# A change to a kernel

A Trainium2 kernel in Tile for eight cores. Each change is traced through the code before it is run; then its result is given, and at the end why.

## The inputs

From the reference program:

~~~python
D_MODEL = 1024
BATCH = 1
SEQ = 256
DEPTH = 2
GRID_W = 64
CTX_LEN = 256
ROPE_BASE = 10000.0
ROPE_DIM = 64
ROPE_FREQS = ROPE_DIM // 4
NORM_EPS = 1e-6
MASK_VALUE = -1e30
DIFF_HEADS = 4
DIFF_DIM = 64
DIFF_VDIM = 2 * DIFF_DIM
DIFF_QBLOCK = 128
HGRN_HEADS = 4
HGRN_DK = 128
HGRN_DV = 128
HGRN_CHUNK = 64
SWA_Q_HEADS = 8
SWA_KV_HEADS = 2
SWA_GROUP = SWA_Q_HEADS // SWA_KV_HEADS
SWA_DIM = 64
WINDOW = 128
SWA_BLOCK = 128
BRANCH_WIDTH = 512
N_BRANCHES = 3
D_FF = 4 * D_MODEL
SPLIT_SIZES = (DIFF_HEADS * 2 * DIFF_DIM, DIFF_HEADS * 2 * DIFF_DIM, DIFF_HEADS * DIFF_VDIM,
               HGRN_HEADS * HGRN_DK, HGRN_HEADS * HGRN_DK, HGRN_HEADS * HGRN_DK,
               HGRN_HEADS * HGRN_DV, HGRN_HEADS * HGRN_DV,
               SWA_Q_HEADS * SWA_DIM, SWA_KV_HEADS * SWA_DIM, SWA_KV_HEADS * SWA_DIM,
               N_BRANCHES * D_MODEL)
IN_WIDTH = sum(SPLIT_SIZES)
F32 = jnp.float32
kernel_name = "hybrid_diffattn_hgrn2_swa_dit"
def setup_float32(seed: int = 0) -> dict:
    key = jax.random.key(0)
    ks = jax.random.split(key, 17)
    def nrm(k, shape, scale):
        return jax.random.normal(k, shape, F32) * scale
    return {
        "x": nrm(ks[0], (BATCH, SEQ, D_MODEL), 1.0),
        "c": nrm(ks[1], (BATCH, D_MODEL), 1.0),
        "ctx": nrm(ks[2], (BATCH, CTX_LEN, D_MODEL), 1.0),
        "c_ctx": nrm(ks[3], (D_MODEL,), 1.0),
        "w_ada": nrm(ks[4], (DEPTH, D_MODEL, 6 * D_MODEL), 0.5 * D_MODEL ** -0.5),
        "b_ada": nrm(ks[5], (DEPTH, 6 * D_MODEL), 0.01),
        "norm_g": 1.0 + nrm(ks[6], (DEPTH, 4, D_MODEL), 0.02),
        "w_in": nrm(ks[7], (DEPTH, D_MODEL, IN_WIDTH), D_MODEL ** -0.5),
        "diff_lambda": nrm(ks[8], (DEPTH, 4, DIFF_DIM), 0.1),
        "diff_subln": 1.0 + nrm(ks[9], (DEPTH, DIFF_VDIM), 0.02),
        "hgrn_lb": nrm(ks[10], (DEPTH, 2, HGRN_HEADS * HGRN_DK), 0.1),
        "hgrn_norm": 1.0 + nrm(ks[11], (DEPTH, HGRN_DV), 0.02),
        "swa_sink": nrm(ks[12], (DEPTH, SWA_Q_HEADS), 0.5),
        "w_branch": nrm(ks[13], (DEPTH, N_BRANCHES, BRANCH_WIDTH, D_MODEL), BRANCH_WIDTH ** -0.5),
        "w_out": nrm(ks[14], (DEPTH, D_MODEL, D_MODEL), D_MODEL ** -0.5),
        "w_mlp_up": nrm(ks[15], (DEPTH, D_MODEL, D_FF), D_MODEL ** -0.5),
        "w_mlp_down": nrm(ks[16], (DEPTH, D_FF, D_MODEL), D_FF ** -0.5),
    }
def setup_float32(seed=0):
    import zlib
    import numpy as np
    out = dict(_drawn_inputs(seed))
    spreads = {}
    factors = {'norm_g': 3.203,
     'diff_lambda': 4.901,
     'diff_subln': 8.0,
     'hgrn_lb': 8.0,
     'hgrn_norm': 8.0,
     'swa_sink': 8.0}
    for name, (base, spread) in spreads.items():
        noise = np.random.default_rng([zlib.crc32(name.encode()), seed]).standard_normal(out[name].shape)
        drawn = base * np.exp(spread * noise) if base else spread * noise
        out[name] = __import__('jax').numpy.asarray(drawn.astype(out[name].dtype))
    for name, factor in factors.items():
        out[name] = (out[name] * factor).astype(out[name].dtype)
    return out
def setup_inputs():
    return {k: jnp.asarray(v).astype(jnp.bfloat16) for k, v in setup_float32(0).items()}
~~~

## The kernel

This version passes the check below. Parts that the changes do not touch are left out, as marked.

~~~python
import math
import numpy as np
import ml_dtypes
import concourse.bass as bass
import concourse.tile as tile
from concourse import mybir
BF = mybir.dt.bfloat16
F32 = mybir.dt.float32
F16 = mybir.dt.float16
U16 = mybir.dt.uint16
ACT = mybir.ActivationFunctionType
OP = mybir.AluOpType
# ... lines 13 to 17 left out
def _consts():
# ... lines 19 to 40 left out
        same = (s // (2 * m)) == (t // (2 * m))
# ... lines 42 to 46 left out
    same = (s // 4) == (t // 4)
# ... lines 48 to 51 left out
    masks.append((same & (s <= t)).astype(np.float32))
    fwd = np.stack(mats + masks, axis=1)
    bwd = fwd[::-1, :, ::-1]
    cdir = np.stack([fwd, bwd]).reshape(2, P, 14 * P)
    cf = ((idx[:, None] % 32 == idx[None, :] % 32) & (idx[:, None] // 64 == idx[None, :] // 64)).astype(np.float32) / 1024
    fl = np.zeros((2, P, 8), np.float32)
    fl[0, :, 0] = 1.0
    fl[1, :, 1] = 1.0
    for d in range(2):
        fl[d, :, 4:8] = [d, 1 - d, 1 - d, d]
    ind = np.zeros((P, 2, 32), np.float32)
    for b_ in range(2):
        ind[idx, b_, 2 * (idx % 16) + b_] = 1.0
    ind = ind.reshape(P, 64)
# ... lines 66 to 71 stand in the diff
        self.t = 0.0
        self.end = 0.0
        self.pe_end = 0.0
    def op(self, eng, cost):
        ready = self.t if eng == "PE" else max(self.t, self.pe_end)
        start = max(self.free[eng], ready)
        self.free[eng] = start + cost
        end = start + cost + 0.15
        self.end = max(self.end, end)
        if eng == "PE":
            self.pe_end = max(self.pe_end, end)
# ... lines 83 to 89 stand in the diff
        self._e, self._c, self._n = eng, clock, name
    def __getattr__(self, nm):
        f = getattr(self._e, nm)
        def call(*a, **k):
            out = k.get("out", a[0] if a else None)
            if out is not None and hasattr(out, "shape"):
                n = 1
                for d in list(out.shape)[1:]:
                    n *= d
                wide = any(getattr(x, "dtype", None) == F32 for x in list(a) + list(k.values()))
                if self._n == "PE":
                    f32 = getattr(k.get("rhs"), "dtype", None) == F32
                    c = max(n, 56) * 0.0005 * (4 if f32 else 1) * (0.5 if out.shape[0] <= 64 else 1)
                elif self._n == "ACT":
                    c = 0.1 + 0.00083 * n + (0.093 if "accum_out" in k else 0) + (1.3 if nm == "preload_act_table_set" else 0)
                else:
                    c = 0.07 + n * (0.00105 if wide else 0.0005)
                self._c.op(self._n, c)
            return f(*a, **k)
        return call
def kernel(tc, ins, outs):
    nc = tc.nc
    G = nc.gpsimd
    clock = Clock()
    V, S, T = Meter(nc.vector, clock, "DVE"), Meter(nc.scalar, clock, "ACT"), Meter(nc.tensor, clock, "PE")
    cbf_d, cdir_d, cf_d, fl_d, ind_d = [nc.inline_tensor(a, name=n) for a, n in zip(_consts(), ("cbf", "cdir", "cff", "cfl", "cind"))]
    pid = nc.sync.partition_id()
    hd = pid // 2
    dr = pid % 2
    kvh = pid // 4
    pool = tc.alloc_tile_pool(name="main", bufs=1) if False else None
    with tc.sbuf_pool(name="w", bufs=1) as wp, tc.sbuf_pool(name="a", bufs=1) as ap, \
            tc.sbuf_pool(name="wk", bufs=2) as kp, tc.sbuf_pool(name="wq", bufs=4) as qp, tc.psum_pool(name="ps", bufs=8) as pp, \
            tc.manual_schedule(engines={mybir.EngineType.PE, mybir.EngineType.Activation, mybir.EngineType.DVE, mybir.EngineType.SP}):
        def ps(dt=F32):
            return pp.tile([128, 512], F32, name="ps", tag="b") if dt == F32 else pp.tile([128, 1024], BF, name="psb", tag="b")
        def bc(a, axis, n):
            a = a.unsqueeze(axis)
            shp = list(a.shape)
            shp[axis] = n
            return a.to_broadcast(shp)
        def dma(out, in_, gate=None):
            r = nc.sync.dma_start(out=out, in_=in_)
            if gate is not None:
                tc.add_manual_dep(r.ins, gate.ins.name, mybir.DependencyInfo(mybir.DependencyClass.Sync, mybir.DependencyReason.DATA), reason="prefetch window")
            return r
        def adma(out, in_):
            return nc.scalar.dma_start(out=out, in_=in_)
        NAT = "natural_log_exp_and_others"
        cb = wp.tile([128, 1280], BF, name="cb")
# ... lines 140 to 161 left out
        def load_win(l, part, w=None, gate=None):
            if w is None:
# ... lines 164 to 173 left out
            for dst, c0, off, n in parts[part]:
                dma(out=dst[:, :, c0:c0 + n], in_=src[:, :, bass.ds(off, n)], gate=gate)
# ... lines 176 to 187 left out
        t1 = ps(BF)
# ... lines 189 to 198 left out
        def ada_cols(ws):
            t = ps()
# ... lines 201 to 207 left out
        def exchange(pairs, **pat):
# ... lines 209 to 214 left out
            clock.free["POOL"] = clock.end = max(clock.free["POOL"], clock.t, clock.end) + 1.6 + nb / 360e3
# ... lines 216 to 219 left out
        def mod_tables(raw, l, ch, n, name):
            sh = wp.tile([128, 8, 2], F32, name=f"sh{name}")
            gs = wp.tile([128, 8, 2], F32, name=f"gs{name}")
            o = l * 48 + ch * 8
            last["mod"] = V.tensor_tensor(out=sh[:], in0=raw[:, 0:8, :], in1=bc(bT[:, o:o + 8], 2, 2), op=OP.add)
            V.tensor_tensor(out=gs[:], in0=raw[:, 8:16, :], in1=bc(bT[:, o + 8:o + 16], 2, 2), op=OP.add)
            g = l * 32 + n * 8
            V.scalar_tensor_tensor(out=gs[:], in0=gs[:], scalar=1.0, in1=bc(gT[:, g:g + 8], 2, 2), op0=OP.add, op1=OP.mult)
            return gs, sh
        mods = {}
        last = {}
# ... lines 231 to 242 left out
        def in_sq(i, eng):
            if eng is S:
# ... lines 245 to 254 left out
        def in_transpose(s):
            tt = []
            for q in range(4):
                t = ps()
# ... lines 259 to 265 left out
        def in_mod(s, tt):
            gs, sh = mods[0, 0]
            for kk in (0, 4, 1, 5, 2, 6, 3, 7):
                src = tt[kk // 2][:, (kk % 2) * 256:(kk % 2) * 256 + 256]
                k = KC[kk]
                if kk >= 4:
                    S.activation(out=h0[s][:, kk, :], in_=src, func=ACT.Identity, scale=gs[:, k, s:s + 1], bias=sh[:, k, s:s + 1])
                else:
                    V.tensor_scalar(out=h0[s][:, kk, :], in0=src, scalar1=gs[:, k, s:s + 1], scalar2=sh[:, k, s:s + 1], op0=OP.mult, op1=OP.add)
# ... lines 275 to 283 left out
        t1 = ps(BF)
# ... lines 285 to 294 left out
        load_win(0, 1, win[0], gate=gate0)
# ... lines 296 to 300 left out
        def load_mlp(l, gate=None):
            up = wp.tile([128, 8, 512], BF, name="up")
            dn = wp.tile([128, 4, 1024], BF, name="dn")
            dma(out=up[:], in_=ins["w_mlp_up"][l, :, bass.ds(pid * 512, 512)].rearrange("(k p) f -> p k f", p=128), gate=gate)
            dma(out=dn[:], in_=ins["w_mlp_down"][l, bass.ds(pid * 512, 512), :].rearrange("(k p) f -> p k f", p=128), gate=gate)
            return up, dn
        def load_merge(l):
            wb = wp.tile([128, 12, 1024], BF, name="wb", tag="wb")
            wo = wp.tile([128, 8, 1024], BF, name="wo", tag="wo")
            def part(js, gate=None):
                for j in js:
                    if j < 3:
                        dma(out=wb[:, 4 * j:4 * j + 4, :], in_=ins["w_branch"][l, j].rearrange("(k p) f -> p k f", p=128), gate=gate)
                    else:
                        q = j - 3
                        dma(out=wo[:, 4 * q:4 * q + 4, :], in_=ins["w_out"][l, q * 512:(q + 1) * 512].rearrange("(k p) f -> p k f", p=128), gate=gate)
            return wb, wo, part
        lamr = ap.tile([128, 2, 4, 64], BF, name="lamr", tag="gs")
        dma(out=lamr[:].rearrange("p l v d -> p (l v d)"), in_=ins["diff_lambda"].rearrange("l v d -> (l v d)").partition_broadcast(128))
        sink = wp.tile([128, 2], BF, name="sink")
        lbr = wp.tile([128, 2, 128], BF, name="lbr")
        for l in range(2):
            dma(out=sink[:, l:l + 1], in_=ins["swa_sink"][l, bass.ds(pid, 1)].partition_broadcast(128))
            dma(out=lbr[:, l, :], in_=ins["hgrn_lb"][l, bass.ds(dr, 1), bass.ds(hd * 128, 128)].rearrange("o f -> (o f)").partition_broadcast(128))
        wad0 = [ap.tile([128, 4, 512], BF, name=f"wad0{q}", tag=f"snd{q}") for q in range(2)]
        wad1 = [ap.tile([128, 4, 512], BF, name=f"wad1{q}", tag=f"hTb{q}") for q in range(2)]
        wad2 = [ap.tile([128, 4, 256], BF, name=f"wad2{q}", tag=f"at{q}") for q in range(2)]
        for w, l, off in ((wad0, 0, pid * 512 + 2048), (wad1, 1, pid * 768)):
            for q in range(2):
                dma(out=w[q][:], in_=ins["w_ada"][l, q * 512:(q + 1) * 512, bass.ds(off, 512)].rearrange("(k p) f -> p k f", p=128))
        for q in range(2):
            dma(out=wad2[q][:], in_=ins["w_ada"][1, q * 512:(q + 1) * 512, bass.ds(pid * 768 + 512, 256)].rearrange("(k p) f -> p k f", p=128))
        for h in range(2):
            for q, nm in enumerate(("ctx", "x")):
                dma(out=xs[q * 64 + h * 32:q * 64 + h * 32 + 32, :], in_=ins[nm][0, bass.ds(pid * 32, 32), h * 512:(h + 1) * 512])
        dma(out=cf[:], in_=cf_d[:, :])
        dma(out=eb[:], in_=ind_d.rearrange("p (b m) -> p b m", b=2))
# ... lines 338 to 344 stand in the diff
        lams = wp.tile([128, 4], F32, name="lams")
        lame = wp.tile([128, 4], F32, name="lame")
        sgn = wp.tile([128, 2], F32, name="sgn")
        lbd = wp.tile([128, 128], F32, name="lbd")
        lb1 = wp.tile([128, 128], F32, name="lb1")
        olb1 = wp.tile([128, 128], F32, name="olb1")
        ysc = wp.tile([128, 4], F32, name="ysc")
        def scalars():
            V.tensor_copy(out=sinkf[:], in_=sink[:])
            gdone["sink"] = clock.end
            for l in range(2):
                V.tensor_tensor(out=lamp[:, l], in0=lamr[:, l, 0::2, :], in1=lamr[:, l, 1::2, :], op=OP.mult)
            V.tensor_reduce(out=lams[:], in_=lamp[:].rearrange("p l v d -> p (l v) d"), axis=AX.X, op=OP.add)
            S.activation(out=lame[:], in_=lams[:], func=ACT.Exp)
            yield
            for l in range(2):
                li = 0.8 - 0.6 * math.exp(-0.3 * l)
# ... lines 362 to 364 left out
            gdone["sgn"] = clock.end
            yield
        def bounds():
# ... lines 368 to 373 left out
            gdone["lb"] = clock.end
        def readout_scales():
            t = ps(BF)
            T.transpose(out=t[:, 0:68], in_=pr2[:], identity=ident[0:68, 0:68])
            V.tensor_copy(out=gT[:, 64:68], in_=t[:, 64:68])
            for l in range(2):
                li = 0.8 - 0.6 * math.exp(-0.3 * l)
                V.tensor_scalar(out=ysc[:, 2 * l:2 * l + 1], in0=gT[:, 64 + l:65 + l], scalar1=0.5 * (1.0 - li), scalar2=None, op0=OP.mult)
                V.tensor_scalar(out=ysc[:, 2 * l + 1:2 * l + 2], in0=gT[:, 66 + l:67 + l], scalar1=0.25, scalar2=None, op0=OP.mult)
            gdone["ysc"] = clock.end
        xr = ap.tile([128, 512], F32, name="xr")
        ROWS = {(0, 1): slice(0, 128), (0,): slice(0, 64), (1,): slice(64, 128)}
        def stats_of(sg):
            R = ROWS[sg]
            st = kp.tile([128, 4], F32, name=f"st{sg[-1]}")
# ... lines 389 to 391 left out
        def residual(sg, y, g2, st, norm=True):
# ... lines 393 to 401 left out
            t = ps()[R]
            T.matmul(t[:, 0:1], lhsT=pair(R), rhs=st[R, 0:1], start=True, stop=True)
            r = kp.tile([128, 4], F32, name=f"rstd{q}")[R]
            if norm:
# ... lines 406 to 409 left out
                t2 = ps()[R]
# ... lines 411 to 413 left out
            r2 = kp.tile([128, 1], F32, name=f"r2{q}")
# ... lines 415 to 425 left out
        def exchange_h(sg, xb, r2, gs_sh, tag):
            R = ROWS[sg]
            P = 64 * len(sg)
            gs, sh = gs_sh
            dg = kp.tile([128, 128], BF, name=f"dg{sg[0]}")
            V.tensor_scalar(out=dg[R, R], in0=ident[R, R], scalar1=r2[R, :], scalar2=None, op0=OP.mult)
            t = ps()
# ... lines 433 to 442 left out
            def mul(q, e):
                V.tensor_tensor(out=tmp[q][:, 2 * e:2 * e + 2], in0=tv[:, 2 * e:2 * e + 2, sg.index(q)], in1=pj(gs, e, q), op=OP.mult)
            def add(q, e):
                last["h"] = V.tensor_tensor(out=mine[q][:, 2 * e:2 * e + 2], in0=tmp[q][:, 2 * e:2 * e + 2], in1=pj(sh, e, q), op=OP.add)
# ... lines 447 to 455 left out
        def ada_rest():
# ... lines 457 to 460 left out
            last["ada"] = V.tensor_copy(out=m1[:], in_=ada_cols(tiles_of(wad1, 4) + tiles_of(wad2, 2))[:, 0:12])
# ... lines 462 to 470 left out
        def mod_rest(l, n):
# ... lines 472 to 475 left out
            gq = kp.tile([128, 8, ns], F32, name="gq_")
            V.tensor_tensor(out=gq[:], in0=chunk(l, ch)[:, :, sg[0]:2], in1=bc(bT[:, o:o + 8], 2, ns), op=OP.add)
            gb = kp.tile([128, 8, ns, 32], BF, name="gb")
# ... lines 479 to 481 left out
            t = ps()
# ... lines 483 to 498 left out
        gdone = {}
        streams = []
        def spawn(g, prio, delay=0.0):
            streams.append([max(clock.t, clock.end) + delay, prio, g, False])
        def chain(*gens):
            for g in gens:
                yield from g
        def mixer(l, hs, post):
# ... lines 507 to 509 left out
            NQ = 4 - i0
# ... lines 511 to 525 left out
            gs = ap.tile([128, 8, 3, NQ * 16], BF, name="gs", tag="gs")
            gr = ap.tile([128, 8, 3, NQ * 16], BF, name="gr", tag="gr")
# ... lines 528 to 535 left out
            def mark(k):
                done[k] = max(clock.t, clock.end)
            def need(*keys):
                both = lambda: {**gdone, **done}
                while not all(k in both() for k in keys):
                    yield BLOCK
                d = both()
                clock.t = max([clock.t] + [d[k] for k in keys])
            def projT(c0, sg, w=wT, width=128):
                t = ps()
# ... lines 546 to 550 left out
            def z_proj(q):
                t = ps()
# ... lines 553 to 556 left out
            def z_chain(sg):
# ... lines 558 to 573 left out
                for q in sg:
# ... lines 575 to 578 left out
                        kr = ap.tile([128, 512], F32, name="kr")
                        S.activation(out=u[:, sl], in_=u[:, sl], func=ACT.Ln, bias=1.0)
                        S.activation(out=kr[:, sl], in_=zf[:, sl], func=ACT.Exp, scale=-1.0)
                        V.tensor_tensor(out=nf[:, sl], in0=L1[:, sl], in1=u[:, sl], op=OP.subtract)
                        V.tensor_tensor(out=v3(kn[:, sl]), in0=v3(kr[:, sl]), in1=bc(olb1[:], 1, 2), op=OP.mult)
                    mark(("z", q))
                yield
            def kn_T(sg):
                t = ps(BF)
                o = sg[0] * 256
                n = len(sg) * 256
                for i in range(n // 128):
                    T.transpose(out=t[:, i * 128:(i + 1) * 128], in_=kn[:, o + i * 128:o + (i + 1) * 128], identity=ident)
                V.tensor_copy(out=kTt[:, o:o + n], in_=t[:, 0:n])
                mark("kT")
                yield
            def sigmoid(t, n, nm):
                c_ = kp.tile([128, 256], F32, name="sgc")
                V.tensor_scalar(out=c_[:, 0:n], in0=t[:, 0:n], scalar1=-80.0, scalar2=None, op0=OP.max)
                S.activation(out=c_[:, 0:n], in_=c_[:, 0:n], func=ACT.Exp, scale=-1.0)
                S.activation(out=c_[:, 0:n], in_=c_[:, 0:n], func=ACT.Ln, bias=1.0)
                return c_
            def hq_proj():
                t = projT(256, qs)
                tq = ap.tile([128, 512], F32, name="tq", tag="kr")
                if full:
                    yield from need(("z", 0), ("z", 1))
                    S.activation(out=tq[:, 0:nq], in_=t[:, 0:nq], func=ACT.Tanh, scale=0.5)
                    V.scalar_tensor_tensor(out=qh[:, 0:nq], in0=tq[:, 0:nq], scalar=1.0, in1=t[:, 0:nq], op0=OP.add, op1=OP.mult)
                else:
                    c_ = sigmoid(t, nq, "q")
                    yield
                    S.activation(out=tq[:, 0:nq], in_=c_[:, 0:nq], func=ACT.Exp, scale=-1.0)
                    V.scalar_tensor_tensor(out=qh[:, 0:nq], in0=tq[:, 0:nq], scalar=2.0, in1=t[:, 0:nq], op0=OP.mult, op1=OP.mult)
                mark("qh")
                yield
            def rotary(raw, c0, sg, scale, key):
# ... lines 616 to 620 left out
                if 1 in sg:
                    lo = o + n - 256
                    t2 = ps()
                    T.matmul(t2[:, 0:256], lhsT=swapm, rhs=raw[:, lo:lo + 256], start=True, stop=True)
                    rs = kp.tile([128, 256], BF, name="rs")
                    rc = kp.tile([128, 256], BF, name="rc")
                    V.tensor_tensor(out=rc[:], in0=raw[:, lo:lo + 256], in1=cosT, op=OP.mult)
                    V.tensor_tensor(out=rs[:], in0=t2[:, 0:256], in1=sinT, op=OP.mult)
                    V.tensor_tensor(out=raw[:, lo:lo + 256], in0=rc[:], in1=rs[:], op=OP.add)
                for q in sg:
                    mark((key, q))
                yield
            def values(sg, which=("hv", "dv", "sv")):
                for c0, w, nm in ((128, 128, "hv"), (256, 128, "dv"), (384, 64, "sv")):
                    t = ps()
                    i_ = [2 * q + e for q in sg for e in range(2)]
                    for kk in range(8):
# ... lines 638 to 648 stand in the diff
                    i = i0 + n_
                    for k in range(8):
                        T.matmul(t[:, n_ * 64:(n_ + 1) * 64], lhsT=hs[i // 2][:, k, i % 2::2], rhs=wN[:, KC[k], 448:512], start=k == 0, stop=k == 7)
                gt_ = ap.tile([128, 256], F32, name="gt_")
                m = nq // 2
                yo = Y[:, :, 320:384]
                f3 = lambda a: a.rearrange("p (i f) -> p i f", f=64)
                if full:
                    S.activation(out=gt_[:, 0:m], in_=t[:, 0:m], func=ACT.Tanh, scale=0.5)
                    V.scalar_tensor_tensor(out=yo, in0=f3(gt_[:, 0:m]), scalar=1.0, in1=f3(t[:, 0:m]), op0=OP.add, op1=OP.mult)
                else:
                    c_ = sigmoid(t, m, "g")
                    yield
                    S.activation(out=gt_[:, 0:m], in_=c_[:, 0:m], func=ACT.Exp, scale=-1.0)
                    V.scalar_tensor_tensor(out=yo, in0=f3(gt_[:, 0:m]), scalar=2.0, in1=f3(t[:, 0:m]), op0=OP.mult, op1=OP.mult)
                mark("g")
                yield
            def m_gate(j):
                t = ps()
                for q in qs:
                    o = (q - qs[0]) * 256
# ... lines 670 to 676 stand in the diff
                    last["proj"] = S.activation(out=go, in_=v4(t[:, 0:nq]), func=ACT.Tanh, scale=0.5)
                else:
# ... lines 679 to 690 stand in the diff
                    merge_w[1][2]((4,), gate=last["proj"])
                mark("sent")
                print("VT sent", l, clock.end)
                yield
            def decay(w):
                t = ps()
                for n_ in range(NQ):
                    i = i0 + n_
                    T.matmul(t[:, n_ * 128:(n_ + 1) * 128], lhsT=nf[:, i * 128:(i + 1) * 128], rhs=cd[:, w, :], start=True, stop=True)
                return t
            def states():
                yield from need(("z", 0), ("z", 1), ("hv", 0), ("hv", 1))
                t = ps()
                T.matmul(t[:], lhsT=cd[:, 1, :], rhs=nf[:], start=True, stop=True)
                tt_ = ps()
# ... lines 706 to 708 left out
                al = kp.tile([128, 4], F32, name="al")
# ... lines 710 to 713 left out
                gk = ps()
# ... lines 715 to 727 left out
                yield
                V.scalar_tensor_tensor(out=sc[:], in0=sg[:, 1, :], scalar=al[:, 0:1], in1=sc[:], op0=OP.mult, op1=OP.add)
                V.scalar_tensor_tensor(out=St[:, 2, :], in0=sc[:], scalar=al[:, 3:4], in1=s2[:, 0, :], op0=OP.mult, op1=OP.add)
                V.scalar_tensor_tensor(out=St[:, 3, :], in0=sc[:], scalar=al[:, 2:3], in1=s2[:, 1, :], op0=OP.mult, op1=OP.add)
                mark("St")
                yield
            def qdecay():
                yield from need(("z", 1), "qh")
                t = decay(0)
                S.activation(out=qd[:, 0:nq], in_=t[:, 0:nq], func=ACT.Exp)
                yield
                V.tensor_tensor(out=qd[:, 0:nq], in0=qd[:, 0:nq], in1=qh[:, 0:nq], op=OP.mult)
                mark("qd")
                yield
            def level(lev):
                yield from need(("z", 1), "qh", "kT")
                t = decay(2 + lev)
                e = kp.tile([128, 512], BF, name="e")
                S.activation(out=e[:, 0:nq], in_=t[:, 0:nq], func=ACT.Exp)
                e2 = e
                if lev == 5:
                    e2 = ap.tile([128, 512], BF, name="e2")
                    S.activation(out=e2[:, 0:nq], in_=t[:, 0:nq], func=ACT.Exp, scale=-1.0)
                yield
                xq = kp.tile([128, 512], BF, name="xq")
                xk = kp.tile([128, 512], BF, name="xk")
                V.tensor_tensor(out=xq[:, 0:nq], in0=e[:, 0:nq], in1=qh[:, 0:nq], op=OP.mult)
                V.tensor_tensor(out=xk[:, 0:nq], in0=e2[:, 0:nq], in1=kq, op=OP.mult)
                yield
                g = ps()
                for n_ in range(NQ):
                    sl = slice(n_ * 128, (n_ + 1) * 128)
                    T.matmul(g[:, sl], lhsT=xk[:, sl], rhs=xq[:, sl], start=True, stop=True)
                yield
                V.copy_predicated(out=Am[:, 0:nq].rearrange("p (i f) -> p i f", f=128), mask=bc(cd[:, 8 + lev, :].bitcast(U16), 1, NQ), data=g[:, 0:nq].rearrange("p (i f) -> p i f", f=128))
                mark(("lev", lev))
                yield
            def hgrn_out(q):
                t = ps()
                for e in range(2):
                    n_ = 2 * (q - qs[0]) + e
                    for c in range(2):
                        o0 = ((q - qs[0]) * 2 + c) * 128 + e
# ... lines 771 to 776 left out
                last["y"] = S.activation(out=Y[:, n_:n_ + 2, 128:256], in_=t[:, 0:256].rearrange("p (i f) -> p i f", f=128), func=ACT.Copy, scale=0.5)
            def attn(n_, m):
# ... lines 779 to 781 left out
                yield from need(("q", i // 2), *[("k", q) for q in ks])
                pr = slice(m * 64, m * 64 + 64)
                t = ps()
# ... lines 785 to 789 left out
                nm = qp.tile([128, 1], F32, name="nm")
                sm = qp.tile([128, 1], F32, name="sm")
                rc = qp.tile([128, 1], F32, name="rc_")
# ... lines 793 to 795 left out
                else:
                    yield from need("sink")
                    mx = qp.tile([128, 1], F32, name="mx")
# ... lines 799 to 801 left out
                pb = qp.tile([128, 512], BF, name="pb")
                S.activation(out=pb[:, 0:nk], in_=t[:, 0:nk], func=ACT.Exp, bias=nm[:], accum_out=sm[:])
                if m == 1:
                    se = qp.tile([128, 1], F32, name="se")
                    S.activation(out=se[:], in_=sinkf[:, l:l + 1], func=ACT.Exp, bias=nm[:])
                yield
                if m == 0:
                    yield from need("sgn")
# ... lines 810 to 814 left out
                tp = ps(BF)
# ... lines 816 to 818 left out
                pT = qp.tile([128, 512], BF, name="pT")
                V.tensor_copy(out=pT[:, 0:nk], in_=tp[:, 0:nk])
                yield from need(*[("dv" if m == 0 else "sv", q) for q in ks])
                yield
                o = ps()
                dv = 128 if m == 0 else 64
                vc = 128 if m == 0 else 256
                for kt in range(nk // 128):
                    T.matmul(o[:, 0:dv], lhsT=pT[:, kt * 128:(kt + 1) * 128], rhs=Vt[:, kt, vc:vc + dv], start=kt == 0, stop=kt == nk // 128 - 1)
                yield
                yc = 0 if m == 0 else 256
                S.activation(out=Y[:, n_, yc:yc + dv], in_=o[:, 0:dv], func=ACT.Copy, scale=rc[:])
                mark(("a", n_, m))
                yield
            def finish():
                yield from need("g", "sent", "St", "qd", *[("lev", v) for v in range(6)], *[("a", n_, m) for n_ in range(NQ) for m in range(2)])
                print("VT fin", l, clock.t)
                for q in reversed(qs):
                    hgrn_out(q)
                alltoall([(Yrt[32 * (q - qs[0]):32 * (q - qs[0]) + 32], Y[:, 2 * (q - qs[0]):2 * (q - qs[0]) + 2, :]) for q in reversed(qs)], "R (S t) b f -> S (t b) R f")
# ... lines 839 to 844 stand in the diff
            def wait_seg(q):
                while q not in hs:
                    yield BLOCK
                clock.t = max(clock.t, hs["t", q])
            if full:
                at0 = lambda t, g, p: streams.append([t, p, g, False])
                at0(13.0, z_chain((0, 1)), 0)
                at0(14.0, hq_proj(), 1)
                at0(14.5, chain(need(("z", 0), ("z", 1)), kn_T((0, 1))), 0)
# ... lines 854 to 860 stand in the diff
                    at0(17.0, chain(*gs_), 1)
                for i in range(4):
                    at0(17.0, chain(*at_[i::4]), 2)
                at0(30.0, finish(), 0)
                return
            on = lambda q, *g: chain(wait_seg(q), *g)
# ... lines 867 to 874 stand in the diff
            spawn(chain(level(1), level(4), qdecay()), 3)
            spawn(chain(level(2), level(5)), 3)
            spawn(states(), 1)
            for g in at_:
                spawn(g, 1)
# ... lines 880 to 885 stand in the diff
            t = ps()
            for b in range(2):
                for h in range(4):
                    o = (b * 4 + h) * nt
                    for c in range(2):
                        T.matmul(t[:, o:o + nt], lhsT=Yr[:, 2 * h + c, b * 128:(b + 1) * 128], rhs=idn, start=c == 0, stop=c == 1)
            t2 = ps()
            for b in range(2):
                for h in range(4):
                    o = (b * 4 + h) * nt
                    for c in range(2):
                        T.matmul(t2[c * 64:(c + 1) * 64, o:o + nt], lhsT=Yr[:, 2 * h + c, 256 + 64 * b:320 + 64 * b], rhs=idn, start=True, stop=True)
            yT = ap.tile([128, 12, nt], BF, name="yT")
            yv = yT[:].rearrange("p k t -> p (k t)")
            got = V.tensor_scalar(out=yv[:, 2 * n4:3 * n4], in0=t2[:, 0:n4], scalar1=0.5, scalar2=None, op0=OP.mult)
            mlp_w[l] = load_mlp(l, gate=got)
            if l == 0:
                win[1] = load_win(1, 0, gate=got)
                load_win(1, 1, win[1], gate=got)
            sq = ap.tile([128, 512], BF, name="msq", tag="kTt")
            ssq = (ps(), ps())
# ... lines 907 to 915 left out
            gtmp = ap.tile([128, 256], BF, name="gtmp")
            gv = gr[:].rearrange("p r j t -> p (r j) t")
            mg = {j: ap.tile([128, 512], BF, name=f"mg{j}", tag=("kn", "nhi", "qd")[j]) for j in range(3)}
            def branch(j, c0, c1):
                z = ps()
                for ct in range(c0, c1):
                    for k in range(4):
                        T.matmul(z[:, ct * nt:(ct + 1) * nt], lhsT=wb[:, 4 * j + k, ct * 128:(ct + 1) * 128], rhs=yT[:, 4 * j + k, :], start=k == 0, stop=k == 3)
                return z
            def gated(j, z, c0, c1):
                a = dict(scalar=1.0, op0=OP.add) if l == 0 else dict(scalar=2.0, op0=OP.mult)
                c3 = lambda v: v.rearrange("p (c t) -> p c t", t=nt)
                V.scalar_tensor_tensor(out=c3(mg[j][:, c0 * nt:c1 * nt]), in0=gv[:, 8 * j + c0:8 * j + c1, :], in1=c3(z[:, c0 * nt:c1 * nt]), op1=OP.mult, **a)
# ... lines 929 to 937 stand in the diff
            V.scalar_tensor_tensor(out=yv[:, n4:2 * n4], in0=t[:, n4:2 * n4], scalar=ysc[:, 2 * l + 1:2 * l + 2], in1=gtmp[:, 0:n4], op0=OP.mult, op1=OP.mult)
            gated(2, z2, 0, 8)
            yield
            z0 = branch(0, 0, 8)
            gated(0, z0, 0, 8)
            acc(0, 2, 0, 8)
            yield
            y = ps()
            zs = [branch(1, 0, 4), branch(1, 4, 8)]
            for v, z in enumerate(zs):
                gated(1, z, 4 * v, 4 * v + 4)
                acc(1, 0, 4 * v, 4 * v + 4)
                for k in range(4 * v, 4 * v + 4):
                    for si, q in enumerate(sg):
                        for h in range(2):
                            r0 = q * 64 + h * 32
                            T.matmul(y[r0:r0 + 32, :], lhsT=mg[1][:, k * nt + si * 32:k * nt + si * 32 + 32], rhs=wo[:, k, h * 512:(h + 1) * 512], start=k == 0, stop=k == 7)
            yield y
        def mlp(l, q, h):
            up, dn = mlp_w[l]
            at = ap.tile([128, 4, 256], BF, name=f"at{q}")
            tu = [ps() for _ in range(2)]
            for kk in range(8):
# ... lines 961 to 967 stand in the diff
                V.tensor_tensor(out=at[:, 2 * e:2 * e + 2].rearrange("p f t -> p (f t)"), in0=rl[:], in1=rl[:], op=OP.mult)
# ... lines 969 to 974 stand in the diff
                    for f in range(4):
                        T.matmul(t[:], lhsT=at[:, f, b::2], rhs=dn[:, f, h_ * 512:(h_ + 1) * 512], start=f == 0, stop=f == 3)
                    if b == 0:
# ... lines 978 to 985 stand in the diff
            for h_ in range(2):
                for b in range(2):
                    r0 = q * 64 + h_ * 32
                    T.matmul(y[r0:r0 + 32, :], lhsT=eb[:, b, :], rhs=rec[:, h_, b, :], start=b == 0, stop=b == 1)
# ... lines 990 to 998 stand in the diff
            if l == 0:
                G.tensor_copy(out=xr[:], in_=xs[:])
            st = stats_of(sg)
            o = []
            yield from run(merge(l, sg, Yr, gr), o)
            while (l, 0) not in G2 or (l, 1) not in mods:
                yield BLOCK
            yield from run(residual(sg, o[-1], G2[l, 0], st), o)
            xb, r2, update = o[-1]
            h = exchange_h(sg, xb, r2, mods[l, 1], "hTb")
# ... lines 1009 to 1014 stand in the diff
            yield
        def post2(l, q, h, st):
            o = []
            yield from run(mlp(l, q, h), o, stop=True)
            while (l, 1) not in G2:
                yield BLOCK
            if l == 0:
                while (1, 0) not in mods or "lb" not in gdone:
                    yield BLOCK
# ... lines 1024 to 1031 stand in the diff
                else:
                    merge_w[1] = load_merge(1)
                    merge_w[1][2]((2, 0, 1, 3), gate=last["h"])
            else:
                yield from run(residual((q,), o[-1], G2[l, 1], st, norm=False), o)
                xb = o[-1][0]
                fin = wp.tile([64, 8, 512], BF, name="fin", tag="wT")
                gather([(fin[h_ * 32:h_ * 32 + 32], xb[64 + h_ * 32:64 + h_ * 32 + 32, :]) for h_ in range(2)])
                for h_, e in ((0, nc.sync), (1, nc.scalar)):
                    e.dma_start(out=outs[0][0, :, h_ * 512:(h_ + 1) * 512].rearrange("(r t) f -> t r f", t=32), in_=fin[h_ * 32:h_ * 32 + 32, :, :])
            yield
        def aux():
            readout_scales()
            yield
# ... lines 1046 to 1051 stand in the diff
            bounds()
            yield
            yield from mod_rest(1, 0)
            mod_cols(1, 2)
            yield from mod_rest(1, 2)
        clock.free.update(PE=13.0, ACT=14.0, DVE=14.0, POOL=10.0)
        mixer(0, {0: h0[0][:], 1: h0[1][:]}, post)
        while streams:
            runnable = [e for e in streams if not e[3]]
            assert runnable
            now = clock.free["PE"]
            e = min(runnable, key=lambda e: (max(e[0], now), e[1], e[0]))
            clock.t = e[0]
            try:
                e[3] = clock.step(e[2]) is BLOCK
                e[0] = clock.t
# ... lines 1068 to 1071 left out
            if not e[3] or ended:
                for o in streams:
                    if o is not e:
                        o[3] = False
~~~

## The check

Each version is built for the chip and then run in the instruction-level simulator with its race detector on. The run must end, and the outputs must be finite and agree with the reference within bounds. A version can fail by a data race, a semaphore race, a deadlock, NaN or inf, wrong values, a read of memory that it has not written, or a refusal by the build. The simulator fills memory that was never written with NaN and refuses most reads of bytes that still belong to an earlier tile. Tile gives a tile its slot at its first write; tiles of one tag take their slots in the order in which the code first writes them, while other ready work may be reordered; a deadlock over slots is found when the kernel is built. The race detector takes semaphore waits and drains, with what follows from them, as order. Queue order serves between TensorE's matmuls and transposes, except in the row-tile case below; on another engine it does not order a compute instruction's write after an earlier compute instruction's read, whatever the distance. It also counts as data races, when nothing orders them, two engines on one PSUM bank and 32-partition quadrant, reads included; two matmuls from different row tiles of one tiling mode into one bank and quadrant; and two Pool instructions in which different Q7 cores both read or both write the same 16 partitions, the cores being counted from each operand's start partition. A wait on an engine's compute instruction covers its earlier compute instructions. Most reads of SBUF or PSUM bytes last written under another tensor's name are refused, padding included.

## Change 1, to the kernel above

~~~diff
--- before.py
+++ after.py
@@ -66,6 +66,7 @@
     b = lambda a: np.ascontiguousarray(a).astype(ml_dtypes.bfloat16)
     return b(cbf), np.ascontiguousarray(cdir).astype(np.float16), np.ascontiguousarray(cf), np.ascontiguousarray(fl), b(ind)
 BLOCK = object()
+NOWAIT = object()
 class Clock:
     def __init__(self):
         self.free = {"PE": 0.0, "ACT": 0.0, "DVE": 0.0, "POOL": 0.0}
@@ -83,7 +84,8 @@
     def step(self, g):
         self.end, self.pe_end = self.t, 0.0
         v = next(g)
-        self.t = max(self.t, self.end)
+        if v is not NOWAIT:
+            self.t = max(self.t, self.end)
         return v
 class Meter:
     def __init__(self, eng, clock, name):
@@ -338,7 +340,7 @@
         dma(out=pr2[64:66, :], in_=ins["diff_subln"][:, :])
         dma(out=pr2[66:68, :], in_=ins["hgrn_norm"][:, :])
         merge_w = {0: load_merge(0)}
-        merge_w[0][2]((2,))
+        merge_w[0][2]((2, 0, 1))
         mlp_w = {}
         sinkf = wp.tile([128, 2], F32, name="sinkf")
         lamp = ap.tile([128, 2, 2, 64], F32, name="lamp", tag="gr")
@@ -638,11 +640,11 @@
                         for n_, i in enumerate(i_):
                             T.matmul(t[:, n_ * w:(n_ + 1) * w], lhsT=hs[i // 2][:, kk, (i % 2) * 128:(i % 2) * 128 + 128], rhs=wN[:, KC[kk], c0:c0 + w], start=kk == 0 and n_ == 0, stop=kk == 7 and i == i_[-1])
                         if kk == 3:
-                            yield
+                            yield NOWAIT
                     S.activation(out=Vt[:, i_[0]:i_[-1] + 1, c0 - 128:c0 - 128 + w], in_=t[:, 0:len(i_) * w].rearrange("p (i f) -> p i f", f=w), func=ACT.Copy)
                     for q in sg:
                         mark((nm, q))
-                    yield
+                    yield NOWAIT
             def g_gate():
                 t = ps()
                 for n_ in range(NQ):
@@ -670,7 +672,7 @@
                     for k in range(8):
                         T.matmul(t[:, o:o + 256], lhsT=wT[:, KC[k], 384 + 128 * j:512 + 128 * j], rhs=hs[q][:, k, :], start=k == 0, stop=k == 7)
                     if q == 0:
-                        yield
+                        yield NOWAIT
                 go = gs[:, :, j, :].rearrange("p s (i t) -> p i s t", t=32)
                 v4 = lambda a: a.rearrange("p (i s t) -> p i s t", s=8, t=32)
                 if full:
@@ -679,12 +681,14 @@
                     c_ = sigmoid(t, nq, "m")
                     yield
                     last["proj"] = S.activation(out=go, in_=v4(c_[:, 0:nq]), func=ACT.Exp, scale=-1.0)
-                yield
+                mark(("m", j))
+                yield NOWAIT
             def m_send():
+                yield from need(("m", 0), ("m", 1), ("m", 2))
                 alltoall([(gr[:].rearrange("p r j t -> p r (j t)"), gs[:].rearrange("p s j t -> p (s j t)"))], "R p (S f) -> S p R f")
                 if full:
                     yield from ada_rest()
-                    merge_w[0][2]((0, 1, 3, 4), gate=last["ada"])
+                    merge_w[0][2]((3, 4), gate=last["ada"])
                 else:
                     while 1 not in merge_w:
                         yield BLOCK
@@ -839,6 +843,7 @@
                 spawn(post(l, qs, Yrt, gr), 0)
                 if full:
                     spawn(aux(), 1)
+                    spawn(aux2(), 4, 24.0)
                     S.preload_act_table_set(NAT)
                 yield
             at_ = [attn(n_, m) for n_ in reversed(range(NQ)) for m in range(2)]
@@ -854,7 +859,7 @@
                 at0(15.0, rotary(rawk, 128, (0, 1), 1.0, "k"), 1)
                 at0(16.0, rotary(rawq, 0, (0, 1), 0.125, "q"), 1)
                 at0(19.0, values((0, 1)), 3)
-                at0(23.0, chain(m_gate(0), m_gate(1), m_gate(2), m_send()), 2)
+                at0(23.0, chain(m_gate(0), m_gate(1), m_gate(2), m_send()), 1)
                 at0(24.0, g_gate(), 3)
                 at0(23.0, scalars(), 3)
                 for i, gs_ in enumerate(((level(0), level(3)), (states(), level(1), level(4)), (level(2), level(5), qdecay()))):
@@ -867,8 +872,8 @@
             spawn(on(1, z_chain((1,)), kn_T((1,))), 0)
             spawn(on(1, hq_proj()), 1)
             spawn(on(1, rotary(rawk, 128, (1,), 1.0, "k"), rotary(rawq, 0, (1,), 0.125, "q"), values((1,))), 2)
-            spawn(on(1, m_gate(0), m_gate(1), m_gate(2), m_send()), 5)
-            spawn(on(1, g_gate()), 6)
+            spawn(on(1, m_gate(0), m_gate(1), m_gate(2), m_send()), 2)
+            spawn(on(1, g_gate()), 3)
             spawn(on(0, z_chain((0,))), 0)
             spawn(on(0, rotary(rawk, 128, (0,), 1.0, "k"), values((0,))), 0)
             spawn(chain(level(0), level(3)), 3)
@@ -880,6 +885,8 @@
             spawn(finish(), 0)
         def merge(l, sg, Yr, gr):
             wb, wo, _ = merge_w[l]
+            while "ysc" not in gdone:
+                yield BLOCK
             nt = 32 * len(sg)
             idn = ident[0:nt, 0:nt]
             n4 = 4 * nt
@@ -929,9 +936,6 @@
             def acc(a, b_, c0, c1):
                 sl = slice(c0 * nt, c1 * nt)
                 V.tensor_tensor(out=mg[a][:, sl], in0=mg[a][:, sl], in1=mg[b_][:, sl], op=OP.add)
-            yield
-            while "ysc" not in gdone:
-                yield BLOCK
             z2 = branch(2, 0, 8)
             V.scalar_tensor_tensor(out=yv[:, 0:n4], in0=t[:, 0:n4], scalar=ysc[:, 2 * l:2 * l + 1], in1=rs_[:, 0:n4], op0=OP.mult, op1=OP.mult)
             V.tensor_tensor(out=gtmp[:, 0:n4], in0=rs_[:, n4:2 * n4], in1=t2[:, n4:2 * n4], op=OP.mult)
@@ -961,7 +965,7 @@
                 for f in range(4):
                     T.matmul(tu[f // 2][:, (f % 2) * 256:(f % 2) * 256 + 256], lhsT=up[:, KC[kk], f * 128:(f + 1) * 128], rhs=h[:, kk, :], start=kk == 0 and f % 2 == 0, stop=kk == 7 and f % 2 == 1)
                 if kk == 3:
-                    yield
+                    yield NOWAIT
             for e in range(2):
                 rl = kp.tile([128, 512], BF, name="rl")
                 S.activation(out=rl[:], in_=tu[e][:], func=ACT.Relu)
@@ -969,6 +973,7 @@
             yield
             rec = ap.tile([128, 2, 2, 512], BF, name=f"rec{q}", tag=f"hTa{q}")
             snd = ap.tile([128, 2, 2, 512], BF, name=f"snd{q}", tag=f"snd{q}")
+            te = 0.0
             for h_ in range(2):
                 for b in range(2):
                     t = ps()
@@ -978,8 +983,10 @@
                         V.tensor_copy(out=snd[:, h_, b, :], in_=t[:])
                     else:
                         last["snd"] = S.activation(out=snd[:, h_, b, :], in_=t[:], func=ACT.Copy)
+                    te = max(te, clock.end)
                     if not (h_ == 1 and b == 1):
-                        yield
+                        yield NOWAIT
+            clock.t = te
             alltoall([(rec[:, h_], snd[:, h_]) for h_ in range(2)], "R (S t) b f -> S (R t) b f")
             yield
             y = ps()
@@ -990,9 +997,9 @@
             yield y
         def run(g, out, stop=False):
             for v in g:
-                if v is not None and v is not BLOCK:
+                if v is not None and v is not BLOCK and v is not NOWAIT:
                     out.append(v)
-                yield v if v is BLOCK else None
+                yield v if v is BLOCK or v is NOWAIT else None
         h1 = {}
         flags = set()
         def post(l, sg, Yr, gr):
@@ -1009,6 +1016,7 @@
             if l == 0:
                 load_win(1, 2, win[1], gate=last["h"])
                 load_win(1, 3, win[1], gate=last["h"])
+            print("VT h", l, clock.end)
             update()
             for q in reversed(sg):
                 spawn(post2(l, q, h[q], stats_of((q,))), 0 if q == 1 else 1, 0.0 if q == 1 else 2.0)
@@ -1024,8 +1032,8 @@
                 yield from run(residual((q,), o[-1], G2[l, 1], st), o)
                 xb, r2, update = o[-1]
                 h1.update(exchange_h((q,), xb, r2, mods[1, 0], "hTa"))
-                h1["t", q] = clock.end
                 print("VT h1", q, clock.end)
+                h1["t", q] = clock.end + (3.0 if q == 0 else 0.0)
                 if q == 1:
                     update()
                     mixer(1, h1, post)
@@ -1046,6 +1054,7 @@
             yield from mod_rest(0, 0)
             mod_cols(0, 2)
             yield
+        def aux2():
             yield from mod_rest(0, 2)
             mod_cols(1, 0)
             yield
~~~

### Trace

1. The diff in order:
   - A `NOWAIT` sentinel: `Clock.step` then leaves `self.t` unchanged.
   - `merge_w[0][2]((2, 0, 1))`: two more `wb` loads go early on SP, and `m_send` loads only `(3, 4)`.
   - `values`: both yields become `NOWAIT`.
   - `m_gate`: both outer yields become `NOWAIT`, with a new mark `("m", j)`. `m_send` needs the three marks.
   - `aux2()` is split off `aux` and spawned with priority 4 and delay 24.0.
   - The layer 0 gate chain goes from priority 2 to 1. The layer 1 gates go from 5 and 6 to 2 and 3.
   - `merge`: the "ysc" wait moves to the top.
   - `mlp`: `NOWAIT` yields and `te`. `run` passes `NOWAIT` through.
   - `h1["t", q]` gains 3.0 for q = 0, and prints move.

2. Plumbing. Does a sentinel leak as a result? `run` appends only if `v is not NOWAIT`, and `chain` and `on` use `yield from`. `te` starts at 0.0 and takes `max(te, clock.end)`; `clock.end` is reset to at least `self.t` each step, so `clock.t = te` never goes back. This closes.

3. `wb` early. `load_merge(0)` makes one `wb` tile, whose first write was already the `(2,)` part; parts 0 and 1 write other columns `4*j:4*j+4` of it. No slot is newly awaited. The parts for layer 0 still total {2, 0, 1} and {3, 4}, so `wo` is written before use. Closes.

4. `merge`. The "ysc" wait now stands before `t = ps()`, so it holds no PSUM bank. "ysc" is marked by `readout_scales()`, the first act of `aux()`, a separate stream. Nothing here can block it.

5. `aux2`. It fills `G2[0, 1]` and `mods[1, 0]`, which `post2` polls with BLOCK. `aux2` is a stream with a finite start time, so `assert runnable` is met while it is pending. The polling streams may hold `y`, one bank each for q = 0 and 1, out of 8. No cycle is visible in the printed part.

6. The gate chain in layer 0, with real keys. The loop picks the minimum of `(max(e[0], now), e[1], e[0])`. The entries are:
   - `at0(23.0, chain(m_gate(0), m_gate(1), m_gate(2), m_send()), 1)`
   - `at0(23.0, scalars(), 3)`

   While `now` is below 23.0 both have first key 23.0, and the chain wins by priority 1 against 3. The first trip runs `m_gate(0)` for q = 0: eight matmuls of 256 columns, about 1.02 on the PE clock, then `yield NOWAIT`. So `clock.t` stays 23.0 and `e[0]` stays 23.0, while `now` is about 24 or later.

7. Can `scalars()` get in between? The chain's key is now `(now, 1, 23.0)`, that of `scalars()` is `(now, 3, 23.0)`. Streams of priority 0 or 1 may come between, but priority 3 cannot while the chain is runnable. In the `full` path `m_gate` has only the q = 0 yield and the final one, both `NOWAIT`; the `yield` after `sigmoid` belongs to the other path. Nothing there yields BLOCK. The second trip emits the Tanh into `gs` for j = 0, the middle trips do j = 1, and the last emits Tanh for j = 2. The next resume enters `m_send`. Its `need` finds all three marks, so it does not yield, and `alltoall` is emitted in that step. Therefore all three writes of `gs` and the `alltoall` into `gr` are emitted before the first step of `scalars()`.

   Before the change the plain yields moved `e[0]` to the end of the work, past `now`, and the chain then left room for priority 3 streams.

8. Does that emission order matter? The tags say so, in the pool "a" with `bufs=1`:
   - `lamr = ap.tile([128, 2, 4, 64], BF, name="lamr", tag="gs")`
   - `gs = ap.tile([128, 8, 3, NQ * 16], BF, name="gs", tag="gs")`
   - `lamp = ap.tile([128, 2, 2, 64], F32, name="lamp", tag="gr")`
   - `gr = ap.tile([128, 8, 3, NQ * 16], BF, name="gr", tag="gr")`

   `lamr` is written first, by an early DMA, and read only in `scalars()`: `V.tensor_tensor(out=lamp[:, l], in0=lamr[:, l, 0::2, :], in1=lamr[:, l, 1::2, :], op=OP.mult)`. That instruction is also the first write of `lamp`. A slot goes to a tile at its first write, in the order in which the code writes tiles of one tag.

9. Tag "gs": `lamr`, then `gs`. The Tanh of `m_gate(0)` waits until `lamr` is released, which needs the multiply in `scalars()`. Tag "gr": in the new order `gr` is written first, by `alltoall`, and `lamp` second. So the multiply waits until `gr` is released. `gr` is written from `gs`, and its last readers are `gated(...)` in `merge`, through `gv`.

10. Following the waits: Tanh into `gs` waits for the multiply that reads `lamr`. The multiply waits for the slot of `gr`. `gr` is released only after the `alltoall` and the merge. The `alltoall` reads `gs`, so it waits for the Tanh. The circle closes with no timing in it. A second circle runs through `need("sink")` and `need("sgn")`: attention needs the results of `scalars()`, `finish` needs attention, and `merge` needs `finish` before it releases `gr`.

11. Could another line open it? An unprinted earlier write of `gr` would only put `gr` ahead of `lamp` again. Engine choice does not help: the slot rule follows code order, and the remaining edges are true data dependences. Tile handles semaphores and slots for whatever order it is given, and that order is the circular one.

12. Remaining place: layer 1 gates. `sgc` in `kp` has two slots and could be held by `hq_proj`, `m_gate` and `g_gate` at once; whether the clock lets all three open depends on unprinted lines of `z_chain`. A possible fault only, and of the same kind.

13. Weighing: step 10 holds on every schedule and concerns layer 0, before any output. The forecast is a deadlock over the slots of tags "gs" and "gr", found when the kernel is built.

Verdict before the run: it deadlocks (chance of passing: 6 in 100).

### Result

The version deadlocked.

~~~text
concourse.bass_interp.DeadlockException: Deadlock detected!
Tile gs_336 (needed by I-487, InstActivation from kernel.py::110) is waiting for a slot of tag 'gs' (without tag= or offset=, a tile's tag is its name) of pool 'a' (bufs=1); all of that tag's slots are held by lamr_279.
Tile ps_690 (needed by I-691, InstMatmult from kernel.py::110) is waiting for a slot of tag 'b' of pool 'ps' (bufs=8); all of that tag's slots are held by ps_470, ps_488, ps_506, ps_579, ps_584, ps_659, ps_665, ps_673.
If the tiles on a line above must be live at the same time, raise bufs= for their tag or give some of them another tag.
Core 0, ins I-505, InstActivation from kernel.py::110 deadlocked waiting for instruction I-487, InstActivation from kernel.py::110 to start in instruction I-505
Core 0, ins I-523, InstActivation from kernel.py::110 deadlocked waiting for instruction I-505, InstActivation from kernel.py::110 to start in instruction I-523
Core 0, ins I-526, InstRemoteDMABroadcastHostgenTriggerAnt from kernel.py::213 deadlocked waiting for instruction I-523, InstActivation from kernel.py::110 to complete in instruction I-526
Core 0, ins I-526, InstRemoteDMABroadcastHostgenTriggerAnt from kernel.py::213 deadlocked waiting for instruction I-505, InstActivation from kernel.py::110 to complete in instruction I-526
Core 0, ins I-527, InstRemoteWaitInc from kernel.py::215 deadlocked waiting for instruction I-526, InstRemoteDMABroadcastHostgenTriggerAnt from kernel.py::213 to complete in instruction I-527
Core 0, ins I-642, InstRemoteDMABroadcastHostgenTriggerAnt from kernel.py::211 deadlocked waiting for instruction I-527, InstRemoteWaitInc from kernel.py::215 to start in instruction I-642
Core 0, ins I-643, InstRegisterAlu from kernel.py::211 deadlocked waiting for instruction I-526, InstRemoteDMABroadcastHostgenTriggerAnt from kernel.py::213 to start in instruction I-643
[cut]
~~~

## Trying a fix

Steps 7 to 10 found it: I-487 is the Tanh waiting for gs_336's slot, held by lamr_279. I-505 and I-523 queue behind it, and exchange I-526 waits for them. The multiply in `scalars()` must be emitted first; priority 0 at the same 23.0 fixes that order.

~~~diff
--- before.py
+++ after.py
@@ -862,5 +862,5 @@
                 at0(23.0, chain(m_gate(0), m_gate(1), m_gate(2), m_send()), 1)
                 at0(24.0, g_gate(), 3)
-                at0(23.0, scalars(), 3)
+                at0(23.0, scalars(), 0)
                 for i, gs_ in enumerate(((level(0), level(3)), (states(), level(1), level(4)), (level(2), level(5), qdecay()))):
                     at0(17.0, chain(*gs_), 1)
~~~

Both streams have first key max(23.0, now), so priority 0 beats 1 on every clock. The first step of `scalars()` then writes and reads `lamp` and reads `lamr` before any gate Tanh or exchange, which frees both slots. No tile or byte is added. What remains is a second fault: eight PSUM banks under the new NOWAIT order, or three open `sgc` tiles in layer 1 over two slots. Both look less likely than not. Chance of passing: 77 in 100.

The patched version deadlocked.

~~~text
concourse.bass_interp.DeadlockException: Deadlock detected!
Tile e_2202 (needed by I-2203, InstActivation from kernel.py::110) is waiting for a slot of tag 'e' (without tag= or offset=, a tile's tag is its name) of pool 'wk' (bufs=2); all of that tag's slots are held by e_1960, e_2172.
If the tiles on a line above must be live at the same time, raise bufs= for their tag or give some of them another tag.
Core 0, ins I-2204, InstActivation from kernel.py::110 deadlocked waiting for instruction I-2203, InstActivation from kernel.py::110 to start in instruction I-2204
Core 0, ins I-2205, InstActivation from kernel.py::110 deadlocked waiting for instruction I-2204, InstActivation from kernel.py::110 to start in instruction I-2205
Core 0, ins I-2215, InstActivation from kernels/tile_own_d42fb
~~~

### A second try, on top of the first

The first fault is gone: no line names `gs`, `lamr` or `gr`. One that it hid shows. I-2203 is the Exp into e_2202; e_1960 and e_2172 hold both `e` slots. Three chains run levels, and each `level` yields between its Exp and the multiplies that read `e`. So three can be open over `bufs=2`. A release emitted after I-2203 can sit on DVE behind work that needs ACT, where I-2204 and I-2205 queue. The numbers point to layer 1, likely: there the change put the gates at priority 2, ahead of the levels' 3. A repair must let a level open only when fewer than two are open; `xq` and `xk` need that until the matmuls. A count in `level` serves both layers and costs no bytes. `sgc` has the same slip in layer 1, so `g_gate` waits for "qh".

~~~diff
--- before.py
+++ after.py
@@ -744,6 +744,10 @@
                 mark("qd")
                 yield
+            live = [0]
             def level(lev):
                 yield from need(("z", 1), "qh", "kT")
+                while live[0] > 1:
+                    yield BLOCK
+                live[0] += 1
                 t = decay(2 + lev)
                 e = kp.tile([128, 512], BF, name="e")
@@ -763,4 +767,5 @@
                     sl = slice(n_ * 128, (n_ + 1) * 128)
                     T.matmul(g[:, sl], lhsT=xk[:, sl], rhs=xq[:, sl], start=True, stop=True)
+                live[0] -= 1
                 yield
                 V.copy_predicated(out=Am[:, 0:nq].rearrange("p (i f) -> p i f", f=128), mask=bc(cd[:, 8 + lev, :].bitcast(U16), 1, NQ), data=g[:, 0:nq].rearrange("p (i f) -> p i f", f=128))
@@ -874,5 +879,5 @@
             spawn(on(1, rotary(rawk, 128, (1,), 1.0, "k"), rotary(rawq, 0, (1,), 0.125, "q"), values((1,))), 2)
             spawn(on(1, m_gate(0), m_gate(1), m_gate(2), m_send()), 2)
-            spawn(on(1, g_gate()), 3)
+            spawn(on(1, need("qh"), g_gate()), 3)
             spawn(on(0, z_chain((0,))), 0)
             spawn(on(0, rotary(rawk, 128, (0,), 1.0, "k"), values((0,))), 0)
~~~

With at most two levels between their Exp and their matmuls, the third `e`, `xq` or `xk` always finds a slot whose last reader is already emitted, so no wait points forward. An open level never blocks, so the count falls again. Three `sgc` tiles can no longer be open either. No byte is added. The remaining risk is the eight PSUM banks in layer 1, where four attentions, `states`, gates and the mlp for q = 0 overlap. Chance of passing: 73 in 100.

The patched version passed the check.

The pass confirms that neither deadlock remains in the check; the patched version was not run on a chip. The patch cures both. It gives up a third open level and an earlier gate start; moving `scalars()` first is order the shared tags "gs" and "gr" need. The `sgc` guard was not tested alone, so the pass does not show that the count by itself cures the fault at `e`. The printed message names the two holders of `e`, but not which levels they belong to nor where their last readers were emitted; that part is an inference. "A repair must let a level open only when fewer than two are open" is too strong: more slots, given room, would also do. Only `m_gate` got priority 2: `spawn(on(1, g_gate()), 3)`.

## Why change 1 failed

The rule that decides the case is stated with the check: a tile gets its slot at its first write, and tiles of one tag are first written in code order. Here the code is the order in which the generators emit. Before the change, plain yields and priority 2 likely let `scalars()` in at the first gate's pause, before its Tanh.

The second fault has the same rule with two slots: the last reader of some holder must be able to finish before the new first write. It can when it is emitted earlier and, in turn, waits only for earlier work. With three levels open over two slots it may be emitted later, behind work on the stalled engine. Before the change nothing in the printed code limited the open levels either; the priorities and yields then in force kept the order safe.

On a chip. The build stops while the instructions are being ordered, so no program exists and nothing reaches a chip.

The trace in hindsight. Steps 6 to 10 decided the first fault: the run confirms the uninterrupted gates of step 7 and the edge from `gs` to `lamr` of step 9. Step 6's 1.02 recounts as 8 × 256 × 0.0005 = 1.024. The edge over `gr` in steps 9 and 10 is not in the printed part of the message and stays an inference: the tile lines name `gs` and the eight full PSUM banks, but not `lamp`. The multiply may be held by earlier work on DVE instead, which alone would also close a circle. Step 1 says that prints move, but `print("VT h", l, clock.end)` is new. The trace leaves out program order under `manual_schedule`, which the message shows as waits for an instruction "to start".

Step 12 looked for a second fault of this kind at `sgc` in layer 1; the run found one at `e` in `level()`, which the trace does not count. No run shows the `sgc` doubt as a fault. Step 5 saw no cycle from `aux2`, and the patched version passes with that split as it is.

To carry over. When a change reorders generator streams by priority or yield, list the tiles that share a tag across streams and count how many can be open against `bufs`, in a pool with one slot or more. Check that the last reader of some earlier holder can still finish before the later tile's first write; it is enough that it is emitted earlier and waits only for earlier work.
